# A change to a kernel

A Trainium2 kernel in raw Bass. Each change is traced through the code before it is run; then its result is given, and at the end why.

## The inputs

From the reference program:

~~~python
D_MODEL = 1024
BATCH = 1
SEQ = 512
DEPTH = 2
ATTN_HEADS = 8
HEAD_DIM = 64
ATTN_WIDTH = ATTN_HEADS * HEAD_DIM
DILATED_PATTERNS = ((128, 1), (512, 4), (2048, 16))
REL_BUCKETS = 32
REL_MAX_DISTANCE = 1024
SSD_HEADS = 16
SSD_HEADDIM = 64
SSD_INNER = SSD_HEADS * SSD_HEADDIM
SSD_GROUPS = 2
SSD_STATE = 128
SSD_XBC = SSD_INNER + 2 * SSD_GROUPS * SSD_STATE
SSD_CONV = 7
SSD_CHUNK = 128
SC_WIDTH = 512
SC_CONV = 3
MIX_WIDTH = ATTN_WIDTH + SSD_INNER + SC_WIDTH
N_IN = 3 * ATTN_WIDTH + SSD_INNER + SSD_XBC + 2 * SSD_HEADS + 3 * SC_WIDTH
D_FF = 2816
FFN_CONV = 3
EPS = 1e-6
NEG_INF = -1e30
kernel_name = "hybrid_dilated_ssd_shortconv_encoder"
_drawn_inputs = setup_inputs
def setup_inputs(seed: int = 0) -> dict:
    key = jax.random.key(seed)
    ks = jax.random.split(key, 24)
    nrm = lambda k, shape: jax.random.normal(k, shape, jnp.float32)
    dt0 = jnp.exp(jax.random.uniform(ks[8], (DEPTH, 2, SSD_HEADS), jnp.float32,
                                     math.log(1e-3), math.log(1e-1)))
    return {
        "x": nrm(ks[0], (BATCH, SEQ, D_MODEL)),
        "rel_table": 0.5 * nrm(ks[1], (REL_BUCKETS, ATTN_HEADS)),
        "norm1_g": 1.0 + 0.1 * nrm(ks[2], (DEPTH, D_MODEL)),
        "w_in": nrm(ks[3], (DEPTH, D_MODEL, N_IN)) * D_MODEL ** -0.5,
        "q_norm_g": 1.0 + 0.1 * nrm(ks[4], (DEPTH, HEAD_DIM)),
        "k_norm_g": 1.0 + 0.1 * nrm(ks[5], (DEPTH, HEAD_DIM)),
        "ssd_conv_w": nrm(ks[6], (DEPTH, SSD_CONV, SSD_XBC)) * SSD_CONV ** -0.5,
        "ssd_conv_b": 0.01 * nrm(ks[7], (DEPTH, SSD_XBC)),
        "ssd_dt_bias": dt0 + jnp.log(-jnp.expm1(-dt0)),
        "ssd_a_log": jnp.log(jax.random.uniform(ks[9], (DEPTH, 2, SSD_HEADS), jnp.float32, 1.0, 16.0)),
        "ssd_d": 1.0 + 0.1 * nrm(ks[10], (DEPTH, SSD_HEADS)),
        "ssd_norm_g": 1.0 + 0.1 * nrm(ks[11], (DEPTH, SSD_INNER)),
        "sc_conv_w": nrm(ks[12], (DEPTH, SC_CONV, SC_WIDTH)) * SC_CONV ** -0.5,
        "sc_conv_b": 0.01 * nrm(ks[13], (DEPTH, SC_WIDTH)),
        "w_out": nrm(ks[14], (DEPTH, MIX_WIDTH, D_MODEL)) * MIX_WIDTH ** -0.5,
        "norm2_g": 1.0 + 0.1 * nrm(ks[15], (DEPTH, D_MODEL)),
        "ffn_w_up": nrm(ks[16], (DEPTH, D_MODEL, 2 * D_FF)) * D_MODEL ** -0.5,
        "ffn_conv_w": nrm(ks[17], (DEPTH, FFN_CONV, 2 * D_FF)) * FFN_CONV ** -0.5,
        "ffn_conv_b": 0.01 * nrm(ks[18], (DEPTH, 2 * D_FF)),
        "ffn_w_down": nrm(ks[19], (DEPTH, D_FF, D_MODEL)) * D_FF ** -0.5,
    }
def setup_inputs(seed=0):
    import zlib
    import numpy as np
    out = dict(_drawn_inputs(seed))
    spreads = {}
    factors = {'q_norm_g': 6.744,
     'k_norm_g': 5.996,
     'ssd_conv_b': 3.958,
     'sc_conv_b': 8.0,
     'ffn_conv_b': 6.478}
    for name, (base, spread) in spreads.items():
        noise = np.random.default_rng([zlib.crc32(name.encode()), seed]).standard_normal(out[name].shape)
        drawn = base * np.exp(spread * noise) if base else spread * noise
        out[name] = __import__('jax').numpy.asarray(drawn.astype(out[name].dtype))
    for name, factor in factors.items():
        out[name] = (out[name] * factor).astype(out[name].dtype)
    return out
~~~

## The kernel

This version passes the check below. Parts that the changes do not touch are left out, as marked.

~~~python
import math
from contextlib import ExitStack
import numpy as np
import concourse.bass as bass
from concourse import mybir
F32, F32R = mybir.dt.float32, mybir.dt.float32r
ACT, ALU = mybir.ActivationFunctionType, mybir.AluOpType
P = 128
D_MODEL, SEQ, DEPTH = 1024, 512, 2
HEADS, HEAD_DIM = 8, 64
PATTERNS = ((128, 1), (512, 4), (2048, 16))
BUCKETS, MAX_DISTANCE = 32, 1024
SSD_HEADS, SSD_GROUPS = 16, 2
# ... lines 14 to 17 left out
QT = SEQ // P
CHUNK = KT * P
FF_T = D_FF // P
DOWN_C = -(-FF_T // KT)
# ... lines 22 to 39 left out
XBC_ORDER = (8, 9, 10, 11, 0, 1, 2, 3, 4, 5, 6, 7)
CHUNKS = ([("qk", n) for n in range(8)] + [("dt", 0)] + [("v", j) for j in range(4)] + [("xbc", n) for n in XBC_ORDER]
          + [("sc", j) for j in range(12)] + [("z", t) for t in range(8)] + [("o1", m) for m in range(8)]
          + [("o2", m) for m in range(8)] + [("up", j) for j in range(2 * FF_T)] + [("dn", i) for i in range(DOWN_C * KT)])
NCH = len(CHUNKS)
POS = {c: i for i, c in enumerate(CHUNKS)}
SLOTS = CHUNKS[POS["sc", 0]:POS["o2", 0]]
TILES = ([("qk", n) for n in range(8)] + [("dt", 0)] + [("xbc", n) for n in XBC_ORDER] + [("sc", j) for j in range(12)]
         + [("z", t) for t in range(8)] + [("o1", m) for m in range(8)] + [("o2", h) for h in range(16)] + [("up", j) for j in range(2 * FF_T)] + [("down", m) for m in range(KT)])
def _tile_banks():
# ... lines 50 to 56 stand in the diff
        used[last] += 1
    return place, used
TILE_BANK, BANK_USES = _tile_banks()
XBC_BANK7 = sum(TILE_BANK["xbc", n][0] == 7 for n in XBC_ORDER)
UNITS = 4 * HEADS
PAIRS = UNITS // 2
BLOCKS_BEFORE = [11 * (p + 1) // 2 for p in range(PAIRS)]
LAST_PAIR = {n: min(p for p in range(PAIRS) if BLOCKS_BEFORE[p] >= KT * n) for n in range(1, 12)}
def head_of(u):
    return 2 * (u // 8) + u % 2, u % 8 // 2
# ... lines 67 to 72 stand in the diff
        self.handle, self.per, self.now = handle, per, now
    def at(self, k):
        return self.handle, self.now[0] * self.per + k
class Steps:
    def __init__(self, eng, sem):
        self.eng, self.sem, self.n = eng, sem, 0
    def __call__(self, ins):
        ins.then_inc(self.sem, 1)
        self.n += 1
        self.eng.wait_ge(self.sem, self.n)
def build_trunk(nc, a):
    ctx = ExitStack()
    now = [0]
    def sb(name, shape, dt=F32):
        return ctx.enter_context(nc.sbuf_tensor(f"sb_{name}", shape, dt))
    def region(name, kb, *parts):
        found = {}
        for n, at, shape, dt in parts:
            assert at * 1024 + 4 * math.prod(shape[1:]) <= kb * 1024, n
            with ExitStack() as st:
                if at:
                    st.enter_context(nc.sbuf_tensor(f"pad_{n}", [P, int(at * 256)], F32))
# ... lines 95 to 97 left out
    def sem(name, per=0):
        return Count(ctx.enter_context(nc.semaphore(name)), per, now)
# ... lines 100 to 112 left out
    RCOL = sb("rstd_columns", [P, QT])
    DT = sb("dt", [P, QT, 64])
    DA = sb("dt_a", [P, QT, 64])
    SM = sb("small", [P, 4, QT * 64])
    EW = sb("decays", [P, QT, P])
    WS = sb("state_weights", [P, QT, 64])
# ... lines 119 to 127 left out
    rm = region("region_m", 107,
# ... lines 129 to 133 left out
                ("v", 40, [P, QT, ATTN_W], F32), ("qk_sq", 48, [P, 8, SEQ], F32),
                ("probs_t", 48, [P, 4, QT, P], F32), ("scores", 64, [P, 2, SEQ], F32), ("probs", 68, [P, 4, SEQ], F32),
                ("bias_t", 92, [P, 4, TOEP], F32),
                ("x_tok", 40, [P, QT, 512], F32), ("s_in", 48, [P, 2, 3, SEQ], F32), ("b_tok", 60, [P, QT, P], F32),
# ... lines 138 to 150 left out
    XT, SIN, BT, CS, EA, CB, E = (rm[n] for n in ("x_tok", "s_in", "b_tok", "cs", "exp_cs", "cb", "e"))
    HEAD_E = (E[:, 0, :, :], E[:, 1, :, :], SQ[:, :, :])
    SCC, CX, SCA, SCP, Z = (rm[n] for n in ("sc_c", "sc_cx", "sc_acc", "sc_prod", "z"))
# ... lines 154 to 160 left out
    BANK = ctx.enter_context(nc.psum_tensor("banks", [P, 8, SEQ], F32))
    def bank(i):
        return BANK[:, i, :]
    scratch = nc.dram_tensor("bias_rows", [HEADS, COPIES, REL], F32).ap()
    con_landed, setup_landed = sem("con_landed"), sem("setup_landed")
    gains_landed, par_landed = sem("gains_landed"), sem("par_landed")
    x_landed = [sem(f"x_landed{i}") for i in range(4)]
    x_stored = sem("x_stored")
    sel_done, eps_done = sem("sel_done"), sem("eps_done")
    bias_mm, bias_row = sem("bias_mm"), sem("bias_row")
    bias_stored = sem("bias_stored")
    bias_landed = [sem(f"bias_landed{i}", 32) for i in range(4)]
    w_landed = [sem("w_landed0"), sem("w_landed1")]
    w_hi, w_lo, w_used = sem("w_hi", NCH), sem("w_lo", NCH), sem("w_used", NCH)
    evac = {b: sem(f"evac{b}", BANK_USES[b]) for b in BANK_USES}
    dve_step = sem("dve_step")
    sq_done, sq_added, ss_done = sem("sq_done", 16), sem("sq_added", 14), sem("ss_done", 4)
    ln_done, root_done, square_done = sem("ln_done", 4), sem("root_done", 4), sem("square_done", 1)
    n_hi, n_lo = sem("n_hi", 16), sem("n_lo", 16)
    y_sq, y_tree, y_hi, y_lo = sem("y_sq", 8), sem("y_tree", 4), sem("y_hi", 8), sem("y_lo", 8)
    x_part, x_added, o2_first = sem("x_part", 8), sem("x_added", 8), sem("o2_first", 8)
    qk_sq, qk_ss, qk_ln, qk_root, qk_norm = (sem(n, 8) for n in ("qk_sq_done", "qk_ss", "qk_ln", "qk_root", "qk_norm"))
    qk_high, qk_low = sem("qk_high", 8), sem("qk_low", 8)
    dt_row, r_col = sem("dt_row", 1), sem("r_col", 1)
    xbc_scaled, up_scaled, sca_scaled = sem("xbc_scaled", 12), sem("up_scaled", 2 * FF_T), sem("sca_scaled", 4)
    v_copied = sem("v_copied", 4)
    tap_first, tap_done, silu_done = sem("tap_first", 12), sem("tap_done", 12 * 5), sem("silu_done", 3)
    cx_tap, sca_done, sc_hi, sc_lo = sem("cx_tap", 4), sem("sca_done", 8), sem("sc_hi_done", 4), sem("sc_lo_done", 4)
    at_qk, at_neg, at_exp, at_p = (sem(n, UNITS) for n in ("at_qk", "at_neg", "at_exp", "at_p"))
    at_tr, at_ptc = sem("at_tr", UNITS), sem("at_ptc", UNITS)
    at_pv, at_hi, at_lo = sem("at_pv", UNITS), sem("at_hi", 4), sem("at_lo", 4)
    dt_tr, dt_x, dt_e, dt_w, dt_ln, a_exp, dt_done, lndt_done, da_done = (
        sem(n, 1) for n in ("dt_tr", "dt_x", "dt_e", "dt_w", "dt_ln", "a_exp", "dt_done", "lndt_done", "da_done"))
    cs_mm, cs_row, cs_hi, cs_lo, cs_tr, cs_col, dec_mm, dec_exp, ws_done = (
# ... lines 195 to 202 stand in the diff
    def head_e(h):
        return HEAD_E[h % 8 % 3]
    def par(col, n=1):
        return PAR[:, now[0], col:col + n]
    def column(d, h):
        return d * DIR + h
    def direction_chunk(j):
        d, i = j % 2, j // 2
        return d, (i if d == 0 else QT - 1 - i)
    block = ctx.enter_context(nc.Block())
    @block.sync
    def _(sp):
# ... lines 215 to 229 left out
        for layer in range(DEPTH):
            now[0] = layer
            for pos, (kind, i) in enumerate(CHUNKS):
                if kind == "dt":
                    g = layer * NCH + pos
                    sp.wait_ge(w_lo.handle, g - 1)
                    sp.dma_start(W[:, g % 2, 0:512].rearrange("p (a n) -> p a n", a=2),
                                 a["w_dt"][2 * layer:2 * layer + 2, :, :].rearrange("a p n -> p a n"))\
                        .then_inc(w_landed[g % 2].handle, 16)
                elif kind in ("o1", "o2"):
                    load(pos, a["w_out"], layer * 2 * KT + OUT_ORDER.index((i, int(kind[1]) - 1)))
                elif kind == "up":
                    load(pos, a["w_up"], layer * 2 * FF_T + i)
                elif kind == "dn":
                    last = i % DOWN_C == DOWN_C - 1
                    load(pos, a["w_down"], layer * DOWN_C * KT + i, (FF_T - (DOWN_C - 1) * KT) * P if last else CHUNK)
                else:
                    first = {"qk": C_QK, "v": C_V, "xbc": C_XBC, "z": C_Z, "sc": C_SC}[kind]
                    load(pos, a["w_in"], layer * C_DT + first + i)
                if layer == 0 and (kind, i) == ("qk", 0):
# ... lines 250 to 252 left out
                if layer == 0 and (kind, i) == ("qk", 1):
# ... lines 254 to 257 left out
                if (kind, i) == ("v", 2):
                    if layer == 0:
# ... lines 260 to 263 left out
                for h in range(4, HEADS):
                    if kind == "xbc" and XBC_ORDER.index(i) == 2 + BLOCKS_BEFORE[4 * (h // 2 - 1) - 2] // KT:
# ... lines 266 to 268 left out
        for m in range(KT):
            b, k = TILE_BANK["down", m]
            sp.wait_ge(*evac[b].at(k + 1))
# ... lines 272 to 274 left out
    def _(pool):
# ... lines 276 to 283 left out
        def sum_squares(grp):
            pool.wait_ge(*y_sq.at(4 * grp + 4))
            g.tensor_tensor(SQS[:, 0:2, :], SQS[:, 0:2, :], SQS[:, 2:4, :], ALU.add).then_inc(y_tree.handle, 1)
            pool.wait_ge(*y_tree.at(2 * grp + 1))
            g.tensor_tensor(SQS[:, 0, :], SQS[:, 0, :], SQS[:, 1, :], ALU.add).then_inc(y_tree.handle, 1)
        def scale_states(n):
            grp, j = n // 6, n % 6
            d, c = direction_chunk(j)
            col = column(d, 8 * grp)
            pool.wait_ge(*ws_done.at(1))
            pool.wait_ge(*tok_copied.at(5 * grp + 5))
            if j >= 2:
# ... lines 296 to 304 stand in the diff
        def gate(t):
            pool.wait_ge(*t_read.at(t + 1))
            pool.wait_ge(*z_done.at(t // 4 + 1))
            g.tensor_tensor(XC[:, t, :], XC[:, t, :], Z[:, t % 4, :], ALU.mult).then_inc(y_comb.handle, 1)
        w_low(0)
        w_low(1)
        for layer in range(DEPTH):
            now[0] = layer
            for pos in range(POS["sc", 0]):
                low_after(*CHUNKS[pos])
                if layer == 0 and CHUNKS[pos] == ("qk", 2):
# ... lines 316 to 318 left out
            for s, (kind, i) in enumerate(SLOTS):
                low_after(kind, i)
                if kind == "sc" and i % 3 == 2:
                    t = i // 3
                    pool.wait_ge(*sc_hi.at(t + 1))
                    g.tensor_tensor(rm["ml_sc"][:, t, :], SCP[:, :], rm["mh_sc"][:, t, :].bitcast(F32), ALU.subtract)\
                        .then_inc(sc_lo.handle, 1)
                for grp in range(SSD_GROUPS):
# ... lines 327 to 334 stand in the diff
                    gate(2 * (s - 16))
                    gate(2 * (s - 16) + 1)
                if s in (20, 22, 24):
                    gate(s // 2 - 6)
                if s == 25:
                    gate(7)
# ... lines 341 to 343 left out
            for m in range(KT):
                low_after("o2", m)
            for j in range(2 * FF_T):
                low_after("up", j)
# ... lines 348 to 354 left out
    def _(act):
        sc = nc.scalar
# ... lines 357 to 372 left out
        def root(name, src, mean_scale):
            n = NORMS.index(name)
# ... lines 375 to 378 left out
            sc.activation(dst, dst, ACT.Exp, scale=-0.5).then_inc(root_done.handle, 1)
        def scan_square(t):
            act.wait_ge(*y_comb.at(t + 1))
            if t >= 4:
                act.wait_ge(*ss_done.at(NORMS.index("ssd0") + 1))
            sc.activation(SQS[:, t % 4, :], XC[:, t, :], ACT.Square).then_inc(y_sq.handle, 1)
        def scan_high(t):
            act.wait_ge(*y_comb.at(t + 1))
            sc.activation(mixed("h", 8 + t), XC[:, t, :], ACT.Copy, scale=par(PA_SNG + t)).then_inc(y_hi.handle, 1)
        def qk_root_of(n):
# ... lines 389 to 392 left out
            sc.activation(QKSQ[:, n, :], QKSQ[:, n, :], ACT.Exp, scale=-0.5).then_inc(qk_root.handle, 1)
# ... lines 394 to 417 left out
        for layer in range(DEPTH):
            now[0] = layer
            sc.preload_act_table_set("natural_log_exp_and_others")
            if layer == 0:
# ... lines 422 to 432 left out
            for n in range(8):
                b, k = TILE_BANK["qk", n]
                high_after("qk", n)
                act.wait_ge(*evac[b].at(k + 1))
# ... lines 437 to 450 left out
            sc.activation(SM[:, 1, :], SM[:, 1, :], ACT.Exp).then_inc(dt_e.handle, 1)
            sc.activation(par(PA_ALOG, 64), par(PA_ALOG, 64), ACT.Exp).then_inc(a_exp.handle, 1)
# ... lines 453 to 460 left out
            for c in range(QT):
# ... lines 462 to 464 left out
            high_after("xbc", XBC_ORDER[0])
            centre_tap(0)
            for p in range(PAIRS):
# ... lines 468 to 476 left out
                for n in range(1, 12):
                    if LAST_PAIR[n] == p:
                        high_after("xbc", XBC_ORDER[n])
                if p and p % 4 == 0:
                    at_out(p // 4 - 1)
            centre_tap(11)
# ... lines 483 to 488 stand in the diff
                    act.wait_ge(*cs_mm.at(1))
                    sc.activation(T[0:64, 0, :], BANK[0:64, 2, :], ACT.Copy).then_inc(cs_row.handle, 1)
                    sc.activation(CS[0:64, :], BANK[0:64, 2, :], ACT.Copy).then_inc(cs_hi.handle, 1)
                    act.wait_ge(*dec_mm.at(1))
                    sc.activation(EW[:, :, :], bank(4).rearrange("p (c n) -> p c n", n=P), ACT.Exp).then_inc(dec_exp.handle, 1)
                    for b in (0, 1, 7):
                        last = max(k for (kd, _), (bk, k) in TILE_BANK.items() if kd == "xbc" and bk == b)
                        act.wait_ge(*evac[b].at(last + 1))
                    for part in (BC[:, :, :], XC[:, 0:4, :], XC[:, 4:8, :]):
                        sc.activation(part, part, ACT.Silu).then_inc(silu_done.handle, 1)
                    sc.preload_act_table_set("natural_log_exp_and_others")
                if s in GROUP_AT:
                    grp = GROUP_AT.index(s)
                    for n in range(5):
# ... lines 503 to 518 stand in the diff
                    act.wait_ge(*evac[b].at(n + 1))
                    if t:
# ... lines 521 to 543 stand in the diff
                    act.wait_ge(*x_added.at(KT - 1))
                    for k in range(4, KT - 1):
                        norm_high(1, k)
                high_after("o2", m)
                if m == 0:
                    root("ssd1", bank(6), 1.0 * SSD_GROUPS / SSD_W)
                if 1 <= m < KT - 1:
# ... lines 551 to 558 left out
            for j in range(2 * FF_T):
                t, col = j // 2, PA_FF + 4 * j
                b, _ = TILE_BANK["up", j]
                high_after("up", j)
# ... lines 563 to 569 left out
                if j % 2 == 1:
                    b, n = TILE_BANK["up", j - 1]
                    act.wait_ge(*evac[b].at(n + 1))
                    if t:
                        act.wait_ge(*ff_hi.at(t))
                    sc.activation(FS[:, :], FG[:, t % 2, :], ACT.Silu).then_inc(ff_silu.handle, 1)
            for i in range(DOWN_C * KT):
                high_after("dn", i)
                if i % DOWN_C == DOWN_C - 1 and layer + 1 < DEPTH:
                    b, n = TILE_BANK["down", i // DOWN_C]
                    act.wait_ge(*evac[b].at(n + 1))
                    now[0] = layer + 1
                    norm_high(0, i // DOWN_C)
                    norm_square(0, i // DOWN_C)
                    now[0] = layer
    @block.vector
    def _(dve):
# ... lines 587 to 590 left out
        def setup():
            dve.wait_ge(con_landed.handle, 16)
            v.tensor_tensor(SEL[:, :], con["ident"][:, 0:64], con["ident"][:, 64:128], ALU.add).then_inc(sel_done.handle, 1)
            for r in range(2):
                dve.wait_ge(bias_mm.handle, r + 1)
                v.tensor_tensor(rm["bias_row"][:, 512 * r:512 * r + 512], BANK[0:HEADS, 4 + r, :],
                                rm["log_count"][:, 512 * r:512 * r + 512], ALU.add).then_inc(bias_row.handle, 1)
            dve.wait_ge(par_landed.handle, 16)
        def norm_low(norm, k):
            dve.wait_ge(*n_hi.at(KT * norm + k + 1))
            v.scalar_tensor_tensor(HLO[:, k, :], X[:, k, :], par((PA_N1, PA_N2)[norm] + k), HHI[:, k, :].bitcast(F32),
                                   ALU.mult, ALU.subtract).then_inc(n_lo.handle, 1)
        def norm_add(norm, k):
# ... lines 604 to 606 left out
            v.tensor_tensor(SQ[:, 0, :], SQ[:, 0, :], SQ[:, 1, :], ALU.add).then_inc(sq_added.handle, 1)
        def first_add(k):
# ... lines 609 to 611 left out
            v.tensor_tensor(SQ[:, 0, :], SQ[:, 0, :] if k >= 2 else QKSQ[:, 0, :], QKSQ[:, k, :], ALU.add).then_inc(sq_added.handle, 1)
        def scan_low(t):
            dve.wait_ge(*y_hi.at(t + 1))
            v.scalar_tensor_tensor(mixed("l", 8 + t), XC[:, t, :], par(PA_SNG + t), mixed("h", 8 + t).bitcast(F32),
                                   ALU.mult, ALU.subtract).then_inc(y_lo.handle, 1)
        def root_ready(name):
            dve.wait_ge(*root_done.at(NORMS.index(name) + 1))
        def xbc_scale(i):
            b, _ = TILE_BANK["xbc", XBC_ORDER[i]]
            dve.wait_ge(*w_used.at(POS["xbc", XBC_ORDER[i]] + 1))
            v.tensor_tensor(bank(b), bank(b), RSTD, ALU.mult).then_inc(xbc_scaled.handle, 1)
        def tap(i, m):
            n = XBC_ORDER[i]
            b, _ = TILE_BANK["xbc", n]
# ... lines 626 to 633 left out
            ins = v.scalar_tensor_tensor(acc[:, lo:hi], src[:, lo + o:hi + o], par(PA_CONV7 + 8 * n + t), acc[:, lo:hi],
                                         ALU.mult, ALU.add)
            if m == 5:
                ins.then_inc(evac[b].handle, 1)
            else:
                ins.then_inc(tap_done.handle, 1)
        def qk_scale(n):
            src = (Q, K)[n // 4][:, n % 4, :]
            dve.wait_ge(*qk_root.at(n + 1))
            dve.wait_ge(*evac[TILE_BANK["qk", n][0]].at(TILE_BANK["qk", n][1] + 1))
            v.scalar_tensor_tensor(src, src, par((PA_QG, PA_KG)[n // 4]), QKSQ[:, n, :], ALU.mult, ALU.mult)\
# ... lines 645 to 649 left out
        def at_neg_max(u):
# ... lines 651 to 656 left out
            v.tensor_tensor_reduce(S[:, u % 2, :], bank(2 + u % 2), BIAS[:, h % 4, at:at + SEQ], scale=-1.0, scalar=3e38,
                                   op0=ALU.add, op1=ALU.min, accum_out=NEGMAX[:, u % 4:u % 4 + 1]).then_inc(at_neg.handle, 1)
        def at_normalize(u):
            dve.wait_ge(*at_exp.at(u + 1))
            col = slice(u % 4, u % 4 + 1)
            step(v.reciprocal(RDEN[:, col], DEN[:, col]))
            v.tensor_scalar(PR[:, u % 4, :], PR[:, u % 4, :], RDEN[:, col], None, ALU.mult).then_inc(at_p.handle, 1)
# ... lines 664 to 668 left out
        def seg(h):
            grp, n = h // 8, h % 8
            dve.wait_ge(*ab_mm.at(h + 1))
            if n >= 3:
                dve.wait_ge(*y_mm.at(8 * grp + 2 * ((n - 3) // 2) + 2))
            elif grp:
                dve.wait_ge(*y_mm.at(8))
            if n % 3 == 2:
                dve.wait_ge(*st_mm.at(6 * grp + 6))
# ... lines 678 to 688 stand in the diff
            dve.wait_ge(*yo_mm.at(t + 1))
            dve.wait_ge(*ea_done.at(2 * t + 2))
            spans = (slice(P, SEQ), slice(0, SEQ - P))
            if t:
                dve.wait_ge(*t_read.at(t))
            for d in range(2):
                step(v.tensor_tensor(T[:, d, spans[d]], BANK[:, 4 + d, spans[d]], EA[:, t % 2, d, :], ALU.mult))
            v.tensor_tensor(XC[:, t, spans[0]], XC[:, t, spans[0]], T[:, 0, spans[0]], ALU.add).then_inc(y_read.handle, 1)
        def mask_products(grp):
            dve.wait_ge(*cb_mm.at(grp + 1))
            for d in range(2):
                v.tensor_tensor(chunks(CB[:, d, :]), chunks(bank(6)), con[("le", "ge")[d]].unsqueeze(1).to_broadcast([P, QT, P]),
                                ALU.mult).then_inc(cb_done.handle, 1)
        def state_in(n):
# ... lines 703 to 712 left out
            step(v.tensor_tensor(T[:, d, :].rearrange("p (h e) -> p h e", e=64), SIN[:, d, i - 1, :].rearrange("p (h e) -> p h e", e=64),
                                 EW[:, c, col:col + 8].unsqueeze(2).to_broadcast([P, 8, 64]), ALU.mult))
            dve.wait_ge(*st_mm.at(n + 1))
            v.tensor_tensor(SIN[:, d, i, :], bank(4 + d), T[:, d, :], ALU.add).then_inc(sin_done.handle, 1)
        for layer in range(DEPTH):
            now[0] = layer
            if layer == 0:
# ... lines 720 to 726 left out
            for n in range(8):
                b, _ = TILE_BANK["qk", n]
                dve.wait_ge(*w_used.at(POS["qk", n] + 1))
                v.tensor_tensor((Q, K)[n // 4][:, n % 4, :], bank(b), RSTD, ALU.mult).then_inc(evac[b].handle, 1)
                if n == 0:
                    v.tensor_tensor(RSTD2, RSTD, RSTD, ALU.mult).then_inc(square_done.handle, 1)
                    v.tensor_copy(T[64:128, 0, :], RS[64:128, 0, :]).then_inc(dt_row.handle, 1)
                if n == 0 and layer == 0:
# ... lines 735 to 739 left out
            b, _ = TILE_BANK["dt", 0]
            dve.wait_ge(*w_used.at(POS["dt", 0] + 1))
            v.tensor_tensor(T[0:64, 0, :], BANK[0:64, b, :], RS[0:64, 0, :], ALU.mult).then_inc(evac[b].handle, 1)
# ... lines 743 to 756 left out
            v.tensor_scalar(SM[:, 2, :], SM[:, 1, :], 1.0, None, ALU.add).then_inc(dt_w.handle, 1)
# ... lines 758 to 769 left out
            v.scalar_tensor_tensor(DA[:, :, :], DT[:, :, :], -1.0, par(PA_ALOG, 64).unsqueeze(1).to_broadcast([P, QT, 64]),
                                   ALU.mult, ALU.mult).then_inc(da_done.handle, 1)
# ... lines 772 to 791 left out
            for s, (kind, i) in enumerate(SLOTS):
                if s == 0:
                    at_low(3)
                    dve.wait_ge(*cs_hi.at(1))
                    v.tensor_tensor(CS[64:128, :], BANK[0:64, 2, :], CS[0:64, :].bitcast(F32), ALU.subtract).then_inc(cs_lo.handle, 1)
                    dve.wait_ge(*dec_exp.at(1))
                    v.tensor_tensor(WS[:, :, :], EW[:, :, 0:64], DT[:, :, :], ALU.mult).then_inc(ws_done.handle, 1)
                if s == 1:
                    dve.wait_ge(*cs_tr.at(1))
                    dve.wait_ge(*lndt_done.at(1))
                    step(v.tensor_tensor(AS[:, :, :].rearrange("p c n -> p (c n)"), BANK[:, 3, 0:256], SM[:, 2, :], ALU.subtract))
                    dve.sem_inc(cs_col.handle, 1)
                if s in ROWS_AT:
                    seg(ROWS_AT[s])
# ... lines 806 to 811 left out
                b, n = TILE_BANK[kind, i]
                if kind == "sc" and i % 3 == 0:
# ... lines 814 to 816 left out
                    v.tensor_tensor(SCC[:, :], bank(b), RSTD2, ALU.mult).then_inc(evac[b].handle, 1)
                if kind == "sc" and i % 3 == 1:
                    b0, n0 = TILE_BANK[kind, i - 1]
                    dve.wait_ge(*w_used.at(POS[kind, i] + 1))
                    dve.wait_ge(*evac[b0].at(n0 + 1))
                    v.tensor_tensor(CX[:, :], bank(b), SCC[:, :], ALU.mult).then_inc(evac[b].handle, 1)
                if kind == "sc" and i % 3 == 2:
# ... lines 824 to 827 left out
                    v.tensor_tensor(bank(b), bank(b), RSTD, ALU.mult).then_inc(sca_scaled.handle, 1)
                    dve.wait_ge(*sca_scaled.at(t + 1))
                    v.tensor_tensor(SCP[:, :], bank(b), SCA[:, :], ALU.mult).then_inc(evac[b].handle, 1)
                    dve.wait_ge(*evac[b].at(n + 1))
                    v.tensor_copy(rm["mh_sc"][:, t, :], SCP[:, :]).then_inc(sc_hi.handle, 1)
                if kind == "o1":
                    dve.wait_ge(*w_used.at(POS[kind, i] + 1))
                    v.tensor_tensor(X[:, i, :], bank(b), X[:, i, :], ALU.add).then_inc(evac[b].handle, 1)
                if s in ROWS_AT:
                    weigh(ROWS_AT[s])
                if s in PAIR_AT:
                    combine(PAIR_AT[s])
                if kind == "sc" and i % 3 == 1:
                    t = i // 3
                    dve.wait_ge(*cx_tap.at(t + 1))
                    for tp, o in ((0, -1), (2, 1)):
                        lo, hi = max(0, -o), SEQ - max(0, o)
                        v.scalar_tensor_tensor(SCA[:, lo:hi], CX[:, lo + o:hi + o], par(PA_SC + 4 * t + tp), SCA[:, lo:hi],
                                               ALU.mult, ALU.add).then_inc(sca_done.handle, 1)
                        dve.wait_ge(*sca_done.at(2 * t + 1 + tp // 2))
                if kind == "z":
                    dve.wait_ge(*w_used.at(POS[kind, i] + 1))
                    if i < 4:
                        dve.wait_ge(*sc_lo.at(4))
                    else:
                        dve.wait_ge(*y_comb.at(i - 3))
# ... lines 854 to 861 stand in the diff
                dve.wait_ge(*evac[b1].at(n1 + 1))
                for half in range(2):
                    b, n = TILE_BANK["o2", 2 * m + half]
                    root_ready(f"ssd{half}")
                    dve.wait_ge(*(o2_first.at(m + 1) if half == 0 else w_used.at(POS["o2", m] + 1)))
                    if m:
                        dve.wait_ge(*(x_part.at(m) if half == 0 else x_added.at(m)))
                    v.tensor_tensor(T[:, half, :], bank(b), (RSTD2, rm['rstd_ssd1'][:, :])[half], ALU.mult).then_inc(evac[b].handle, 1)
                    dve.wait_ge(*evac[b].at(n + 1))
                    if half:
                        dve.wait_ge(*x_part.at(m + 1))
                    v.tensor_tensor(X[:, m, :], X[:, m, :], T[:, half, :], ALU.add).then_inc((x_part, x_added)[half].handle, 1)
                    if m == KT - 1 and half == 0:
# ... lines 875 to 884 left out
            for j in range(2 * FF_T):
                t, col = j // 2, PA_FF + 4 * j
                b, n = TILE_BANK["up", j]
                acc = (FG, FV)[j % 2][:, t % 2, :]
                dve.wait_ge(*w_used.at(POS["up", j] + 1))
                v.tensor_tensor(bank(b), bank(b), RSTD, ALU.mult).then_inc(up_scaled.handle, 1)
                dve.wait_ge(*ff_tap.at(j + 1))
                step(v.scalar_tensor_tensor(acc[:, 1:SEQ], BANK[:, b, 0:SEQ - 1], par(col), acc[:, 1:SEQ], ALU.mult, ALU.add))
                v.scalar_tensor_tensor(acc[:, 0:SEQ - 1], BANK[:, b, 1:SEQ], par(col + 2), acc[:, 0:SEQ - 1], ALU.mult, ALU.add)\
                    .then_inc(evac[b].handle, 1)
                if j % 2 == 1:
                    dve.wait_ge(*evac[b].at(n + 1))
# ... lines 897 to 899 left out
                    step(v.tensor_tensor(FP[:, :], FS[:, :], acc, ALU.mult))
                    v.tensor_copy(FHI[:, t, :], FP[:, :]).then_inc(ff_hi.handle, 1)
            for m in range(KT):
                b, n = TILE_BANK["down", m]
                dve.wait_ge(*w_used.at(POS["dn", DOWN_C * m + DOWN_C - 1] + 1))
                v.tensor_tensor(X[:, m, :], bank(b), X[:, m, :], ALU.add).then_inc(evac[b].handle, 1)
                if layer + 1 < DEPTH:
                    now[0] = layer + 1
# ... lines 908 to 910 left out
                    now[0] = layer
    @block.tensor
    def _(pe):
        mm, transpose = nc.tensor.matmul, nc.tensor.transpose
        def bias_rows():
            pe.wait_ge(setup_landed.handle, 48)
            for r in range(2):
                mm(BANK[0:HEADS, 4 + r, :], rm["table"][:, :], rm["onehot"][:, 512 * r:512 * r + 512], start=True, stop=True)\
                    .then_inc(bias_mm.handle, 1)
        def products(out, whi, wlo, hhi, hlo, start, stop):
            mm(out, whi, hhi, start=start, stop=False)
            mm(out, whi, hlo, start=False, stop=False)
            return mm(out, wlo, hhi, start=False, stop=stop)
        def tile_bank(kind, i):
            b, k = TILE_BANK[kind, i]
            if now[0] or k:
                pe.wait_ge(*evac[b].at(k))
# ... lines 928 to 931 left out
        def block_of(kind, i, k, width=P):
# ... lines 933 to 938 left out
        def tile(kind, i, width=P, head=None):
# ... lines 940 to 943 left out
        def norm_sum(norm):
            pe.wait_ge(*sq_added.at(7 * norm + 7))
            mm(bank(6), con["ones"], SQ[:, 0, :], start=True, stop=True).then_inc(ss_done.handle, 1)
        def scan_sum(grp):
            pe.wait_ge(*y_tree.at(2 * grp + 2))
            if grp == 0:
                pe.wait_ge(*y_read.at(7))
            else:
                pe.wait_ge(*root_done.at(NORMS.index("ssd0") + 1))
            mm(bank(6), con["ones"], SQS[:, 0, :], start=True, stop=True).then_inc(ss_done.handle, 1)
        def qk_sum(n):
            b, k = TILE_BANK["qk", n]
# ... lines 956 to 960 left out
            mm(bank(6 + n % 2), con["headones"], QKSQ[:, n, :], start=True, stop=True).then_inc(qk_ss.handle, 1)
        def values(j):
            s = weights("v", j)
            for c in range(QT):
                at = slice(P * c, P * c + P)
                for k in range(2):
                    cols = slice(512 * k, 512 * k + 512)
# ... lines 968 to 970 left out
        def qk_pair(p):
            if p:
                pe.wait_ge(*at_neg.at(2 * p))
            for n, (qs, ks) in enumerate(((QHI, KHI), (QLO, KHI), (QHI, KLO))):
                for u in (2 * p, 2 * p + 1):
                    h, qt = head_of(u)
                    hs = slice(64 * (h % 2), 64 * (h % 2) + 64)
                    ins = mm(bank(2 + u % 2), qs[hs, h // 2, P * qt:P * qt + P], ks[hs, h // 2, :], start=n == 0, stop=n == 2)
                    if n == 2:
                        ins.then_inc(at_qk.handle, 1)
        def turn(u):
# ... lines 982 to 984 left out
            for j in range(QT):
                ins = transpose(BANK[:, 4 + u % 2, P * j:P * j + P], PR[:, u % 4, P * j:P * j + P], con["ident"])
            ins.then_inc(at_tr.handle, 1)
        def pv(p):
# ... lines 989 to 992 left out
            for j in range(QT):
                for u in (2 * p, 2 * p + 1):
                    h, half = 2 * t + u % 2, 64 * (u % 2)
                    ins = mm(BANK[half:half + 64, 6, P * qt:P * qt + P], V[:, j, 64 * h:64 * h + 64], PTS[:, u % 4, j, :],
                             start=j == 0, stop=j == QT - 1)
                    if j == QT - 1:
                        ins.then_inc(at_pv.handle, 1)
        def cumulate():
            pe.wait_ge(*da_done.at(1))
            pe.wait_ge(*at_neg.at(UNITS))
            for c in range(QT):
                for d in range(2):
                    ins = mm(BANK[DIR * d:DIR * d + DIR, 2, P * c:P * c + P], DA[:, c, DIR * d:DIR * d + DIR],
# ... lines 1006 to 1008 left out
            for c in range(QT):
                for d in range(2):
                    mm(BANK[:, 4, P * c + DIR * d:P * c + DIR * d + DIR], con[("gt", "lt")[d]],
                       DA[:, c, DIR * d:DIR * d + DIR], start=True, stop=True)
                ins = mm(BANK[:, 4, P * c + 64:P * c + P], con["ones"], DA[:, c, :], start=True, stop=True)
            ins.then_inc(dec_mm.handle, 1)
        def to_tokens(grp):
            pe.wait_ge(*silu_done.at(2 + grp))
# ... lines 1017 to 1023 stand in the diff
                pe.wait_ge(*dec_exp.at(1))
                pe.wait_ge(*at_lo.at(4))
                pe.wait_ge(*evac[7].at(XBC_BANK7))
            for c in range(QT):
                ins = transpose(BANK[:, 2, P * c:P * c + P], BC[:, grp, P * c:P * c + P], con["ident"])
            ins.then_inc(tok_tr.handle, 1)
            for c in range(QT):
                for m in range(4):
                    ins = transpose(BANK[:, 4 + c, P * m:P * m + P], XC[:, 4 * grp + m, P * c:P * c + P], con["ident"])
                ins.then_inc(tok_tr.handle, 1)
        def chunk_products(grp):
            pe.wait_ge(*tok_copied.at(5 * grp + 5))
            for c in range(QT):
                at = slice(P * c, P * c + P)
                ins = mm(BANK[:, 6, at], BC[:, grp, at], BC[:, 2 + grp, at], start=True, stop=True)
            ins.then_inc(cb_mm.handle, 1)
        def chunk_state(n):
            grp, j = n // 6, n % 6
            d, c = direction_chunk(j)
            pe.wait_ge(*xs_done.at(n + 1))
            if j >= 2:
                pe.wait_ge(*sin_done.at(n - 1))
            mm(bank(4 + d), BT[:, c, :], SQ[:, j % 2, :], start=True, stop=True).then_inc(st_mm.handle, 1)
# ... lines 1047 to 1053 stand in the diff
            if h % 8 == 0:
                pe.wait_ge(*tok_copied.at(5 * (h // 8) + 1))
            if h == 0:
                pe.wait_ge(sel_done.handle, 1)
            for d in range(2):
# ... lines 1059 to 1076 stand in the diff
            if t:
                pe.wait_ge(*y_read.at(t))
            for i in range(QT - 1):
                for d in range(2):
                    c = i + 1 if d == 0 else QT - 2 - i
                    ins = mm(BANK[:, 4 + d, P * c:P * c + P], SIN[:, d, i, at], BC[:, 2 + grp, P * c:P * c + P],
                             start=True, stop=True)
            ins.then_inc(yo_mm.handle, 1)
        def output_first(m, head):
            s, b = weights("o1", m), tile_bank("o1", m)
            for k in range(KT):
                if k == KT // 2 and head is not None:
                    row_sums(head)
                at = slice(P * k, P * k + P)
                ins = products(bank(b), WHI[:, s, at], WLO[:, s, at], mixed("h", k), mixed("l", k), k == 0, k == KT - 1)
            ins.then_inc(w_used.handle, 1)
        def output_scan(m):
            s = weights("o2", m)
            for grp in range(SSD_GROUPS):
                b = tile_bank("o2", 2 * m + grp)
                for k in range(4):
                    if m == 0:
                        pe.wait_ge(*y_lo.at(4 * grp + k + 1))
                    at = slice(P * (4 * grp + k), P * (4 * grp + k) + P)
                    ins = products(bank(b), WHI[:, s, at], WLO[:, s, at], mixed("h", 8 + 4 * grp + k), mixed("l", 8 + 4 * grp + k),
                                   k == 0, k == 3)
                ins.then_inc((o2_first, w_used)[grp].handle, 1)
        for layer in range(DEPTH):
            now[0] = layer
            for n in range(8):
                for k in range(KT):
# ... lines 1108 to 1114 stand in the diff
                if n == 1 and layer == 0:
                    bias_rows()
                if n >= 1:
                    qk_sum(n - 1)
            tile("dt", 0, 64)
            qk_sum(7)
            values(0)
            b, n = TILE_BANK["dt", 0]
            pe.wait_ge(*evac[b].at(n + 1))
            pe.wait_ge(*dt_row.at(1))
            pe.wait_ge(*qk_ln.at(7))
            for c in range(QT):
                ins = transpose(BANK[:, 6, P * c:P * c + P], T[:, 0, P * c:P * c + P], con["ident"])
# ... lines 1128 to 1131 left out
            for k in range(KT):
                block_of("xbc", XBC_ORDER[0], k)
                if k == 4:
                    pe.wait_ge(*qk_low.at(8))
                    pe.wait_ge(*v_copied.at(QT))
# ... lines 1137 to 1140 left out
            for p in range(PAIRS):
                if p + 1 < PAIRS:
                    qk_pair(p + 1)
                for upto in (BLOCKS_BEFORE[p] - 2, BLOCKS_BEFORE[p]):
                    while done < upto:
                        block_of("xbc", XBC_ORDER[1 + done // KT], done % KT)
# ... lines 1147 to 1151 left out
            for s, (kind, i) in enumerate(SLOTS):
                if kind == "o1":
                    output_first(i, ROWS_AT.get(s))
                else:
                    tile(kind, i, head=ROWS_AT.get(s))
# ... lines 1157 to 1159 left out
                if s == 1:
                    pe.wait_ge(*cs_row.at(1))
                    for c in range(QT):
                        ins = transpose(BANK[:, 3, 64 * c:64 * c + 64], T[0:64, 0, P * c:P * c + P], con["ident"][0:64, 0:64])
# ... lines 1164 to 1177 left out
            pe.wait_ge(*y_read.at(8))
# ... lines 1179 to 1227 left out
def kernel(x, rel_table, norm1_g, w_in, q_norm_g, k_norm_g, ssd_conv_w, ssd_conv_b, ssd_dt_bias, ssd_a_log, ssd_d,
# ... lines 1229 to 1236 left out
    sc = np.stack([_blocks(m, KT) for m in (wc, wxin, wb)], axis=2).reshape(DEPTH, 12, P, CHUNK)
# ... lines 1238 to 1243 left out
    up = np.stack(np.split(_blocks(f(ffn_w_up), KT), 2, axis=1), axis=2)
# ... lines 1245 to 1278 left out
~~~

## The check

Each version is built for the chip and then run in the instruction-level simulator with its race detector on. The run must end, and the outputs must be finite and agree with the reference within bounds. A version can fail by a data race, a semaphore race, a deadlock, NaN or inf, wrong values, a read of memory that it has not written, or a refusal by the build. The simulator fills memory that was never written with NaN and refuses most reads of bytes that still belong to an earlier tile. The race detector takes semaphore waits and drains, with what follows from them, as order. Queue order serves between TensorE's matmuls and transposes, except in the row-tile case below; on another engine it does not order a compute instruction's write after an earlier compute instruction's read, whatever the distance. It also counts as data races, when nothing orders them, two engines on one PSUM bank and 32-partition quadrant, reads included; two matmuls from different row tiles of one tiling mode into one bank and quadrant; and two Pool instructions in which different Q7 cores both read or both write the same 16 partitions, the cores being counted from each operand's start partition. A wait on an engine's compute instruction covers its earlier compute instructions. Most reads of SBUF or PSUM bytes last written under another tensor's name are refused, padding included.

## Change 1, to the kernel above

~~~diff
--- before.py
+++ after.py
@@ -50,7 +50,7 @@
     place, used, last = {}, {0: 0, 1: 0, 7: 0}, 1
     for kind, i in TILES:
         if kind in ("xbc", "o2", "up"):
-            last = (1, 7, 0)[(XBC_ORDER.index(i) if kind == "xbc" else i) % 3]
+            last = (1, 7, 0)[{"xbc": XBC_ORDER.index(i) if kind == "xbc" else 0, "o2": i, "up": i + 1}[kind] % 3]
         else:
             last = 1 - last % 7
         place[kind, i] = last, used[last]
@@ -67,6 +67,7 @@
 GROUP_AT = (2, 14)
 ROWS_AT = {GROUP_AT[h // 8] + 3 + h % 8: h for h in range(SSD_HEADS)}
 PAIR_AT = {GROUP_AT[t // 4] + 5 + 2 * (t % 4): t for t in range(SSD_HEADS // 2)}
+EXP_MAX = 3e38
 NORMS = ("norm1", "ssd0", "ssd1", "norm2")
 class Count:
     def __init__(self, handle, per, now):
@@ -195,8 +196,8 @@
         sem(n, 1) for n in ("cs_mm", "cs_row", "cs_hi_done", "cs_lo_done", "cs_tr", "cs_col", "dec_mm", "dec_exp", "ws_done"))
     tok_tr, tok_copied = sem("tok_tr", 10), sem("tok_copied", 10)
     cb_mm, cb_done, xs_done, st_mm, sin_done = sem("cb_mm", 2), sem("cb_done", 4), sem("xs_done", 12), sem("st_mm", 12), sem("sin_done", 12)
-    ab_mm, seg_read, seg_done, e_done, ea_done, g_done, gs_done, y_mm = (
-        sem(n, SSD_HEADS) for n in ("ab_mm", "seg_read", "seg_done", "e_done", "ea_done", "g_done", "gs_done", "y_mm"))
+    ab_mm, seg_read, e_done, ea_done, g_done, y_mm = (
+        sem(n, SSD_HEADS) for n in ("ab_mm", "seg_read", "e_done", "ea_done", "g_done", "y_mm"))
     yo_mm, y_read, t_read, z_copied, y_comb = (sem(n, 8) for n in ("yo_mm", "y_read", "t_read", "z_copied", "y_comb"))
     z_done = sem("z_done", 2)
     ff_tap, ff_silu, ff_hi, ff_lo = sem("ff_tap", 2 * FF_T), sem("ff_silu_done", FF_T), sem("ff_hi_done", FF_T), sem("ff_lo_done", FF_T)
@@ -296,9 +297,6 @@
                 pool.wait_ge(*st_mm.at(n - 1))
             g.tensor_tensor(SQ[:, j % 2, :].rearrange("p (h e) -> p h e", e=64), XT[:, c, :].rearrange("p (h e) -> p h e", e=64),
                             WS[:, c, col:col + 8].unsqueeze(2).to_broadcast([P, 8, 64]), ALU.mult).then_inc(xs_done.handle, 1)
-        def add_directions(h):
-            pool.wait_ge(*g_done.at(h + 1))
-            g.tensor_tensor(head_e(h)[:, 0, :], head_e(h)[:, 0, :], head_e(h)[:, 1, :], ALU.add).then_inc(gs_done.handle, 1)
         def add_backward(t):
             pool.wait_ge(*y_read.at(t + 1))
             g.tensor_tensor(XC[:, t, 0:SEQ - P], XC[:, t, 0:SEQ - P], T[:, 1, 0:SEQ - P], ALU.add).then_inc(t_read.handle, 1)
@@ -327,8 +325,6 @@
                     if 0 <= s - GROUP_AT[grp] < 3:
                         for j in range(2):
                             scale_states(6 * grp + 2 * (s - GROUP_AT[grp]) + j)
-                if s in ROWS_AT:
-                    add_directions(ROWS_AT[s])
                 if s in PAIR_AT:
                     add_backward(PAIR_AT[s])
                 if s in (16, 17):
@@ -483,6 +479,21 @@
             at_evac(UNITS - 2)
             at_evac(UNITS - 1)
             for s, (kind, i) in enumerate(SLOTS):
+                if s in ROWS_AT:
+                    h = ROWS_AT[s]
+                    half = slice(64 * (h % 2), 64 * (h % 2) + 64)
+                    act.wait_ge(*seg_read.at(h + 1))
+                    sc.activation(head_e(h), head_e(h), ACT.Exp).then_inc(e_done.handle, 1)
+                    if h >= 4:
+                        act.wait_ge(*y_read.at(h // 2 - 1))
+                    sc.activation(EA[half, (h // 2) % 2, :, :].rearrange("p d l -> p (d l)"),
+                                  BANK[half, 2:4, :].rearrange("p b s -> p (b s)")[:, P:P + 768], ACT.Exp).then_inc(ea_done.handle, 1)
+                if s and SLOTS[s - 1] in (("z", 3), ("z", 7)):
+                    for last in (SLOTS[s - 1][1] - 1, SLOTS[s - 1][1]):
+                        b, n = TILE_BANK["z", last]
+                        act.wait_ge(*evac[b].at(n + 1))
+                    sc.activation(Z[:, :, :], Z[:, :, :], ACT.Silu).then_inc(z_done.handle, 1)
+                    sc.preload_act_table_set("natural_log_exp_and_others")
                 high_after(kind, i)
                 if s == 0:
                     at_out(3)
@@ -503,16 +514,6 @@
                         act.wait_ge(*tok_tr.at(5 * grp + n + 1))
                         dst = BT[:, :, :].rearrange("p c n -> p (c n)") if n == 0 else XT[:, n - 1, :]
                         sc.activation(dst, bank((2, 4, 5, 6, 7)[n]), ACT.Copy).then_inc(tok_copied.handle, 1)
-                if s in ROWS_AT:
-                    h = ROWS_AT[s]
-                    half = slice(64 * (h % 2), 64 * (h % 2) + 64)
-                    act.wait_ge(*seg_read.at(h + 1))
-                    if h >= 4:
-                        act.wait_ge(*y_read.at(h // 2 - 1))
-                    sc.activation(EA[half, (h // 2) % 2, :, :].rearrange("p d l -> p (d l)"),
-                                  BANK[half, 2:4, :].rearrange("p b s -> p (b s)")[:, P:P + 768], ACT.Exp).then_inc(ea_done.handle, 1)
-                    act.wait_ge(*seg_done.at(h + 1))
-                    sc.activation(head_e(h), head_e(h), ACT.Exp).then_inc(e_done.handle, 1)
                 if kind == "sc" and i % 3 == 1:
                     t = i // 3
                     b, n = TILE_BANK[kind, i]
@@ -521,23 +522,19 @@
                         act.wait_ge(*sc_hi.at(t))
                     sc.activation(SCA[:, :], CX[:, :], ACT.Identity, bias=par(PA_SC + 4 * t + 3), scale=par(PA_SC + 4 * t + 1))\
                         .then_inc(cx_tap.handle, 1)
-                if kind == "z" and i % 4 == 3:
-                    for last in (i - 1, i):
-                        b, n = TILE_BANK[kind, last]
-                        act.wait_ge(*evac[b].at(n + 1))
-                    sc.activation(Z[:, :, :], Z[:, :, :], ACT.Silu).then_inc(z_done.handle, 1)
-                    sc.preload_act_table_set("natural_log_exp_and_others")
                 if 20 <= s < 24:
                     scan_square(s - 20)
                     scan_high(s - 20)
+                if s == 25:
+                    act.wait_ge(*y_read.at(8))
+                    for t in range(4, 7):
+                        scan_high(t)
                 if s == 26:
+                    scan_high(7)
                     root("ssd0", bank(6), 1.0 * SSD_GROUPS / SSD_W)
                     for t in range(4, 7):
                         scan_square(t)
             scan_square(7)
-            act.wait_ge(*y_read.at(8))
-            for t in range(4, 8):
-                scan_high(t)
             for m in range(KT):
                 if m == KT - 1:
                     act.wait_ge(*o2_first.at(KT))
@@ -678,11 +675,9 @@
             columns = AS[:, :, h:h + DIR + 1:DIR].rearrange("p c d -> p d c").unsqueeze(3).to_broadcast([P, 2, QT, P])
             v.tensor_tensor(head_e(h).rearrange("p d (c l) -> p d c l", l=P),
                             BANK[:, 2:4, :].rearrange("p d (c l) -> p d c l", l=P), columns, ALU.subtract).then_inc(seg_read.handle, 1)
-            dve.wait_ge(*seg_read.at(h + 1))
-            v.tensor_scalar(head_e(h), head_e(h), 80.0, None, ALU.min).then_inc(seg_done.handle, 1)
         def weigh(h):
             dve.wait_ge(*e_done.at(h + 1))
-            v.tensor_tensor(head_e(h), head_e(h), CB[:, :, :], ALU.mult).then_inc(g_done.handle, 1)
+            v.scalar_tensor_tensor(head_e(h), head_e(h), EXP_MAX, CB[:, :, :], ALU.min, ALU.mult).then_inc(g_done.handle, 1)
         def combine(t):
             dve.wait_ge(*y_mm.at(2 * t + 2))
             step(v.scalar_tensor_tensor(XC[:, t, :], XC[:, t, :], par(PA_D + t), bank(6 + t % 2), ALU.mult, ALU.add))
@@ -854,8 +849,9 @@
                     v.tensor_tensor(Z[:, i % 4, :], bank(b), RSTD, ALU.mult).then_inc(evac[b].handle, 1)
                 if 20 <= s < 24:
                     scan_low(s - 20)
-            for t in range(4, 8):
-                scan_low(t)
+                if s == 25:
+                    for t in range(4, 8):
+                        scan_low(t)
             dve.wait_ge(*t_read.at(8))
             for m in range(KT):
                 b1, n1 = TILE_BANK["o1", m]
@@ -1017,7 +1013,7 @@
             if grp:
                 pe.wait_ge(*y_read.at(4))
                 pe.wait_ge(*ea_done.at(8))
-                pe.wait_ge(*seg_done.at(8))
+                pe.wait_ge(*seg_read.at(8))
             else:
                 pe.wait_ge(*cs_lo.at(1))
                 pe.wait_ge(*cs_row.at(1))
@@ -1047,7 +1043,7 @@
         def row_sums(h):
             if h:
                 pe.wait_ge(*ea_done.at(h))
-                pe.wait_ge(*seg_done.at(h))
+                pe.wait_ge(*seg_read.at(h))
             else:
                 pe.wait_ge(*cs_lo.at(1))
                 pe.wait_ge(*cs_col.at(1))
@@ -1059,18 +1055,19 @@
                 ins = mm(bank(2 + d), SEL[:, column(d, h):column(d, h) + 1].to_broadcast([P, P]), CS[:, :], start=True, stop=True)
             ins.then_inc(ab_mm.handle, 1)
         def within(t):
-            pe.wait_ge(*gs_done.at(2 * t + 2))
+            pe.wait_ge(*g_done.at(2 * t + 2))
             if t % 4 == 0:
                 pe.wait_ge(*cb_done.at(2 * (t // 4) + 2))
             if t >= 2:
                 pe.wait_ge(*y_read.at(t - 1))
             for c in range(QT):
-                for h in (2 * t, 2 * t + 1):
-                    half = 64 * (h % 2)
-                    ins = mm(BANK[half:half + 64, 6 + t % 2, P * c:P * c + P], XT[:, c, 64 * (h % 8):64 * (h % 8) + 64],
-                             head_e(h)[:, 0, P * c:P * c + P], start=True, stop=True)
-                    if c == QT - 1:
-                        ins.then_inc(y_mm.handle, 1)
+                for d in range(2):
+                    for h in (2 * t, 2 * t + 1):
+                        half = 64 * (h % 2)
+                        ins = mm(BANK[half:half + 64, 6 + t % 2, P * c:P * c + P], XT[:, c, 64 * (h % 8):64 * (h % 8) + 64],
+                                 head_e(h)[:, d, P * c:P * c + P], start=d == 0, stop=d == 1)
+                        if c == QT - 1 and d == 1:
+                            ins.then_inc(y_mm.handle, 1)
         def from_states(t):
             grp, at = t // 4, slice(P * (t % 4), P * (t % 4) + P)
             pe.wait_ge(*sin_done.at(6 * grp + 6))
@@ -1108,7 +1105,7 @@
                     if n == 0:
                         pe.wait_ge(*n_lo.at(k + 1))
                     block_of("qk", n, k)
-                    if (n, k) == (1, 1):
+                    if (n, k) == (1, 1 if layer else 3):
                         if layer == 0:
                             pe.wait_ge(con_landed.handle, 16)
                         norm_sum(0)
~~~

### Trace

1. The hunks in order.
 - `_tile_banks`: "up" tiles take bank index i+1.
 - `EXP_MAX = 3e38` is new. Semaphores `seg_done` and `gs_done` go.
 - Pool loses `add_directions`.
 - ACT does the head Exp, then the `EA` Exp, before `high_after`. The Z Silu moves to the next slot's start. `scan_high(4..6)` moves to s=25 and `scan_high(7)` to s=26.
 - DVE loses the clamp at 80. `weigh` does min then mult. `scan_low(4..7)` moves to s=25.
 - PE waits `seg_read` and `g_done`. `within` accumulates d=0,1 in PSUM. `norm_sum(0)` in layer 0 moves to (1,3).

2. Banks. Up j=0,1,2 now take banks 7,0,1 and j=43 takes bank 0. The last o2 tile (i=15) has bank 1, so up 0 no longer follows on the same bank. Down still starts at `1 - 0 % 7 = 1`, as it did from 7, and alternates 1, 0. Counts in `BANK_USES` are derived from the same list. Down 1 in bank 0 waits for evac of up 43, which covers the bank 7 use of up 42. Layer 1 therefore reaches bank 7 after its last reader.

3. Does removing `seg_done` leave a reader or writer loose? `seg(h)` reads banks 2 and 3 and writes `head_e(h)`, then increments `seg_read`. ACT waits `seg_read.at(h + 1)` before Exp in place and before reading the same banks for EA. PE `row_sums(h)` waits `ea_done.at(h)` and `seg_read.at(h)` before it rewrites banks 2 and 3. For h=0 nothing changes; for h=8 and h=15 both counts cover the previous head. DVE `weigh` waits `e_done.at(h + 1)`. The chain closes.

4. Reuse of `head_e`. Three buffers serve eight heads. `seg(3)` waits y_mm 2, `seg(5)` waits y_mm 4, `seg(7)` waits y_mm 6, and h=8 waits y_mm 8. `y_mm` now increments only at c=3, d=1, once per head, so its total stays 16. Head 0's last read by PE precedes its increment. For the SQ buffer, Pool's `scale_states(6)` waits `tok_copied.at(10)`, behind `to_tokens(1)`, which waits `y_read.at(4)` and so y_mm 8. The deleted Pool wait on `g_done` was not what ordered it.

5. PSUM accumulation in `within`. At c=0 the order is d0 h even (partitions 0-63), d0 h odd (64-127), d1 even, d1 odd. The PSUM page of the Trainium skill says a starting matmul clears bits over the bank in the written quadrants only. The odd head's start touches other quadrants, so the even head's group survives to its d=1. At c=1 the start clears bits of c=0, already complete. K is 128 throughout, so no second row tile appears. The sum equals the former Pool sum.

6. `EA` slots. Head 4 writes EA[:,0], last read by `combine(0)`, and waits y_read 1. Head 15 waits y_read 6, so `combine(5)` is over. Moving it after the head Exp changes no reader.

7. Can ACT block PE by waiting before `high_after`? At s=17 ACT waits seg_read 9. DVE `seg(8)` needs ab_mm 9, issued halfway through PE's tile of s=17, whose weights were split by earlier `high_after` calls. DVE slot 16 waits y_comb 1, from Pool `gate(0)`, which needs z_done 1. The Silu runs at the start of ACT slot 16, before any `high_after` there, once z2 and z3 are evacuated. DVE slot 18 waits y_comb 3 from `gate(2)` at Pool slot 17, behind ACT's `high_after` of 17, itself behind `seg(8)` at the head of DVE slot 17. At s=20 ACT waits seg_read 12; `seg(11)` needs y_mm 10, hence `weigh(9)` at slot 18. No circle appears; PE's placement of `within` is left out.

8. Slots 25 and 26. DVE s=25 evacuates o1 5, runs `combine(7)`, then `scan_low(7)` waits y_hi 8. ACT gives that at s=26, after `high_after("o1", 6)`, which at most needs PE's tile o1 6. That tile's bank was last used by o1 4, evacuated at DVE slot 24. `scan_high(7)` needs y_comb 8 from Pool `gate(7)` at s=25, after y_read 8. `root` comes after it, and PE's scan sum needs only y_tree 2 and y_read 7. The wait can be met.

9. Does the early `scan_high(4)` overwrite something live? It waits y_read 8 and y_comb 5, so PE's and DVE's last reads of the scan buffers are over. Formerly y_comb 8 also held; now `gate(7)` may still read Z[:,3]. Where `mixed("h", 12..15)` and `mixed("l", 12..15)` lie is left out, so this stays open and carries no verdict.

10. Values. Before, `min(x, 80)` kept Exp finite. With A up to 16 and dt around a tenth, the masked side of a 128-token chunk reaches an exponent of hundreds, so Exp overflows to inf in `head_e`. `weigh` computes `min(inf, 3e38)`, then multiplies by CB. CB is an exact 0 on masked entries, giving 0, not NaN. Unmasked exponents are the log of dt plus a non-positive decay, so they stay small and untouched. No instruction multiplies inf itself, and nothing but `weigh` reads it. The check's text asks for finite outputs; whether a transient inf in SBUF counts is not printed.

11. `scalar_tensor_tensor` has operands `head_e` and CB, both SBUF, the same shape [P,2,SEQ], and an immediate scalar: legal. The (1,3) move of `norm_sum` still waits sq_added 7, con_landed is waited before it, and `bias_rows` follows at n=1.

12. Weighing: orders and counts close. The riskiest new access is the inf in `head_e`, closed for the outputs by `EXP_MAX, CB[:, :, :], ALU.min, ALU.mult`; remaining risk is a finiteness check on intermediates, then the hidden overlay of step 9. The forecast is a pass, with E the nearest failure.

Verdict before the run: it passes the check (chance of passing: 66 in 100).

### Result

The version produced NaN or inf.

~~~text
NonfiniteError: dt.float32@sb_e_set:[[2048, 128], [1, 1024]]_acted has 158 nonfinite elements, 0.12054443359375%
~~~

## Trying a fix

Step 10 found this and left open whether a transient inf counts. It does: the Exp result in `sb_e_set`, one head of [128, 1024], holds 158 nonfinite elements, before `weigh` applies `EXP_MAX`. The deleted clamp at 80 must again precede Exp, ordered through `seg_read`.

~~~diff
--- before.py
+++ after.py
@@ -674,6 +674,7 @@
                 dve.wait_ge(*st_mm.at(6 * grp + 6))
             columns = AS[:, :, h:h + DIR + 1:DIR].rearrange("p c d -> p d c").unsqueeze(3).to_broadcast([P, 2, QT, P])
-            v.tensor_tensor(head_e(h).rearrange("p d (c l) -> p d c l", l=P),
-                            BANK[:, 2:4, :].rearrange("p d (c l) -> p d c l", l=P), columns, ALU.subtract).then_inc(seg_read.handle, 1)
+            step(v.tensor_tensor(head_e(h).rearrange("p d (c l) -> p d c l", l=P),
+                                 BANK[:, 2:4, :].rearrange("p d (c l) -> p d c l", l=P), columns, ALU.subtract))
+            v.tensor_scalar(head_e(h), head_e(h), 80.0, None, ALU.min).then_inc(seg_read.handle, 1)
         def weigh(h):
             dve.wait_ge(*e_done.at(h + 1))
~~~

Exp now receives at most 80, so its result stays finite in fp32. `step` orders the clamp after the subtraction, and `seg_read`, still 16 per layer, covers the bank read and the clamp for ACT and PE. The min in `weigh` becomes harmless. `dve_step` gains 16 waits per layer. What the first fault may have hidden is the early `scan_high(4)` over left-out overlays; a pass is the likelier outcome. Chance of passing: 83 in 100.

The patched version passed the check.

The run confirms that a bound before the Exp cures the fault for the check; the patched version was not run on a chip. It gives up one part of the change, the removal of the separate clamp from `seg`, and leaves the min in `weigh` redundant. Since `seg_read` now follows the clamp, the `EA` Exp, too, waits for it.

## Why change 1 failed

The rule comes from the check's failure "NaN or inf": the run shows it applied to a stored intermediate. Before the change, the 80.0 clamp in `seg` kept the exponent below about 88.7, where fp32 exp overflows.

On a chip the result is likely unharmed: the exponents are finite, and the Trainium skill's ScalarE activation page has out-of-range inputs clamped and gives NaN only for a NaN input. Exp should then give a large value or inf, and the min with 3e38 should leave a finite value for the mask's 0.

On a chip. Only the checker objects to this; by the code and the pages no harm to the result on a chip follows (not run).

The trace in hindsight. Step 10 went wrong in its weight, not its arithmetic: it left open "whether a transient inf in SBUF counts". Step 12 then named "a finiteness check on intermediates" as remaining risk, yet forecast a pass because the outputs were closed. The check's text asks for finite outputs, but it also lists "NaN or inf" among the failures without limiting it to outputs.

The printed order was enough. The Exp increments `e_done`, and `weigh` waits for it, so the inf is stored before `EXP_MAX` can act. With an inf derived in step 10, step 12 should have forecast a failure by NaN or inf.

Step 9 left open a possible overlay under `mixed`. The patched version keeps that early `scan_high` and passes, so the check found no fault there.

To carry over. When a clamp before an exponential is replaced by one after it, bound the exponent over masked entries too. If it can pass about 88.7, the stored intermediate is inf, and this check fails on it even where the later clamp and mask would remove it.
